# A change to a kernel

A Trainium2 kernel in raw Bass. Each change is traced through the code before it is run; then its result is given, and at the end why.

## The inputs

From the reference program:

~~~python
D_MODEL = 1024
BATCH = 1
SEQ = 512
DEPTH = 1
CONV_CH = D_MODEL
CONV_WIDTH = 31
N_HEADS = 16
HEAD_DIM = 64
ATTN_DIM = N_HEADS * HEAD_DIM
DILATION_GROUPS = ((128, 1), (512, 4), (2048, 16))
ATTN_BLOCK = 128
D_FF = 2816
FFN_CONV_WIDTH = 3
EPS = 1e-6
SPLITS = (2 * CONV_CH, 2 * CONV_CH + ATTN_DIM, 2 * CONV_CH + 2 * ATTN_DIM, 2 * CONV_CH + 3 * ATTN_DIM)
IN_COLS = 2 * CONV_CH + 3 * ATTN_DIM + 2 * D_MODEL
DEPTH_2 = 2
CHUNK = 64
Q_BLOCK = 128
N_MIXERS = 3
HEAD_DIM_2 = D_MODEL // N_HEADS
INNER = N_HEADS * HEAD_DIM_2
IDX_HEADS = 8
IDX_DIM = 64
TOPK_MAX = 256
DIFF_HEADS = N_HEADS // 2
DIFF_DIM = HEAD_DIM_2
ROPE_THETA = 10000.0
LN_EPS = 1e-5
RMS_EPS = 1e-5
ALPHA = (2.0 * DEPTH_2) ** 0.25
BETA = (8.0 * DEPTH_2) ** -0.25
A_IN = 4 * INNER + IDX_HEADS * IDX_DIM + IDX_HEADS + IDX_DIM
B_IN = 4 * INNER
C_IN = 4 * INNER
_drawn_inputs = setup_inputs
def setup_inputs(seed=0):
    out = dict(first_inputs(seed))
    for name, value in second_inputs(seed + 1).items():
        if name != "x":
            out[name + "_2"] = value
    return out
def setup_inputs(seed=0):
    import zlib
    import numpy as np
    out = dict(_drawn_inputs(seed))
    spreads = {}
    factors = {'gate_b': 8.0, 'conv_b': 3.847, 'q_norm_g': 3.914, 'k_norm_g': 3.407, 'ffn_conv_b': 3.867}
    for name, (base, spread) in spreads.items():
        noise = np.random.default_rng([zlib.crc32(name.encode()), seed]).standard_normal(out[name].shape)
        drawn = base * np.exp(spread * noise) if base else spread * noise
        out[name] = __import__('jax').numpy.asarray(drawn.astype(out[name].dtype))
    for name, factor in factors.items():
        out[name] = (out[name] * factor).astype(out[name].dtype)
    return out
~~~

## The kernel

This version passes the check below. Parts that the changes do not touch are left out, as marked.

~~~python
from contextlib import ExitStack
import concourse.bass as bass
import numpy as np
from concourse import mybir
F32 = mybir.dt.float32
F32R = mybir.dt.float32r
ALU = mybir.AluOpType
ACT = mybir.ActivationFunctionType
AX = mybir.AxisListType
P = 128
SEQ = 512
TT = SEQ // P
D = 1024
KT = D // P
HEADS = 16
HD = 64
PAIRS = HEADS // 2
CW = 31
# ... lines 19 to 23 left out
CHUNK = 64
EPS = 1e-6
LN_EPS = 1e-5
ALPHA = 4.0 ** 0.25
SLAB = KT * P
SLOTS = 4
BIG = 1e30
MARK = -3e38
# ... lines 32 to 37 stand in the diff
    ("qk_b", 2), ("v_b", 8), ("stick", 3 * PAIRS - 2), ("out_b", 8),
]
SLAB0, _n = {}, 0
for _name, _count in PHASES:
    SLAB0[_name] = _n
    _n += _count
SLABS = _n
SLAB_END = {name: SLAB0[name] + count for name, count in PHASES}
TILES = [
    ("glu", 16), ("qkv", 20), ("early", 4), ("v_tail", 4), ("conv_out", 8), ("gates", 12), ("attn_out", 8), ("w_out", 8),
    ("up", 2 * FT), ("down", 8), ("idx", 6), ("q2", 8), ("x_idx", 5), ("kv2", 16), ("g2", 8), ("out_a", 8),
    ("qk_b", 2), ("v_b", 8), ("stick", 3 * PAIRS - 2), ("out_b", 8),
]
TILE0, _n = {}, 8
for _name, _count in TILES:
    TILE0[_name] = _n
# ... lines 54 to 67 left out
def quarters(fill, first):
    at, out = 4 * first, {}
    for i, row in enumerate(fill):
# ... lines 71 to 75 left out
B_QUARTERS, B_SLABS = quarters(B_FILL, B_EARLY)
A_GATES = [(0, 0), (1, 4), (0, 1), (0, 2), (1, 5), (0, 3), (0, 4), (1, 6), (0, 5), (0, 6), (1, 7), (0, 7)]
assert A_SLABS == 16 - A_EARLY == len(A_GATES) and B_SLABS == 8
def slabs_done(table, i, q):
    return [n for n, part in table[i, q] if part == 3]
PROB_AT = [0, P, 3 * P, 6 * P]
PT_BLOCKS = 13
# ... lines 83 to 90 stand in the diff
              cos=TT * 32, sin=TT * 32)
SMALL = dict(ln_g=KT, ln_b=KT, g1=KT, gate_b=2 * KT, conv_b=KT, conv_g=KT, qg=1, kg=1, g2=KT, conv_w=KT * CW,
             fw=2 * FT * FCW, fb=2 * FT)
def columns(widths):
    at, out = 0, {}
    for name, w in widths.items():
        out[name] = slice(at, at + w)
        at += w
    return out, at
C_AT, C_W = columns(CONSTS)
S_AT, S_W = columns(SMALL)
def program(nc, x, wstream, consts, small, lnv, out):
    with ExitStack() as ctx:
        def fixed(name, shape, dt=F32):
            return ctx.enter_context(nc.sbuf_tensor(name, shape, dt))
        sems = {}
        def sem(name):
            if name not in sems:
                sems[name] = ctx.enter_context(nc.semaphore(name))
            return sems[name]
        PSUM = ctx.enter_context(nc.psum_tensor("PSUM", [P, 8, SEQ], F32))
        W_HI = fixed("W_HI", [P, SLOTS, SLAB], F32R)
# ... lines 113 to 131 stand in the diff
        with nc.sbuf_tensor("O_HI", [P, TT, D], F32R) as O_HI:
            with nc.sbuf_tensor("O_LO", [P, TT, D], F32R) as O_LO:
                pass
        QKV = tmp("QKV", [P, 3, TT, D])
        with nc.sbuf_tensor("HEAD_BIAS", [P, 2, SEQ], F32) as HEAD_BIAS:
            pass
        with nc.sbuf_tensor("TRIANGLE", [P, 3, P], F32R) as TRIANGLE:
            with nc.sbuf_tensor("REST_EVEN", [P, 2, 3 * P], F32) as REST_EVEN:
                pass
        MASK = tmp("MASK", [P, MB_W])
        conv = scope.enter_context(ExitStack())
# ... lines 143 to 149 stand in the diff
        QK_SQ = conv.enter_context(nc.sbuf_tensor("QK_SQ", [P, 2, D], F32))
        CONV_HI = conv.enter_context(nc.sbuf_tensor("CONV_HI", [P, KT, SEQ], F32R))
        CONV_SQ = CONV_IN[:, :, 0:SEQ]
        conv.close()
        att = scope.enter_context(ExitStack())
        def attention_buffer(name, shape, dt=F32):
            return att.enter_context(nc.sbuf_tensor(name, shape, dt))
# ... lines 157 to 166 left out
        att.close()
        ix = scope.enter_context(ExitStack())
        def index_buffer(name, shape, dt=F32):
            return ix.enter_context(nc.sbuf_tensor(name, shape, dt))
# ... lines 171 to 181 left out
        ix.close()
        stick = scope.enter_context(ExitStack())
        def stick_buffer(name, shape, dt=F32):
            return stick.enter_context(nc.sbuf_tensor(name, shape, dt))
        STICK_QK_HI = stick_buffer("STICK_QK_HI", [P, 2, 2, SEQ], F32R)
        STICK_QK_LO = stick_buffer("STICK_QK_LO", [P, 2, 2, SEQ], F32R)
        STICK_V = stick_buffer("STICK_V", [P, TT, 2, P], F32R)
        STICK_V_PARTS = STICK_V[:, :, :, :].rearrange("p t h (a d) -> p t (h a) d", d=HD)
        STICK_V_HI, STICK_V_LO = STICK_V_PARTS[:, :, 0:4:3, :], STICK_V_PARTS[:, :, 1:3, :]
        LOW_PRODUCTS = stick_buffer("LOW_PRODUCTS", [P, SEQ])
        TAKEN = stick_buffer("TAKEN", [P, 2, 10 * P])
        REST_ODD = stick_buffer("REST_ODD", [P, 2, SEQ])
        with nc.sbuf_tensor("NORM_GAINS", [P, 2, D], F32) as NORM_GAINS:
            pass
        WT_HI = stick_buffer("WT_HI", [P, 2, PT_BLOCKS, P], F32R)
        WT_LO = stick_buffer("WT_LO", [P, 2, PT_BLOCKS, P], F32R)
        norm_stats = stick_buffer("norm_stats", [P, TT, 2, 6])
        mean_var = stick_buffer("mean_var", [P, TT, 2])
        stick.close()
        scope.close()
# ... lines 202 to 209 stand in the diff
        def rest(q):
            return REST_ODD if q % 2 else REST_EVEN
        def wt_block(wt, q):
            return wt[:, 0:2, q:4 * q + 1:3, :]
        def wt_turned(q):
            n = (q + 1) * P
            if q < 2:
# ... lines 217 to 222 left out
        def o_part(k):
            return slice(k * P, (k + 1) * P)
# ... lines 225 to 227 left out
        w_neg, slab_done = sem("w_neg"), sem("slab_done")
        tile_free = sem("tile_free")
        def cst(name):
            return CONST[:, C_AT[name]]
        def sml(name):
            return SMALLS[:, S_AT[name]]
        ident = cst("ident")
        st_q, st_k = qscale[:, 0:1], sml("kg")
# ... lines 236 to 243 left out
        def after(eng, name, count):
            if count > 0:
                eng.wait_ge(sem(name), count)
        def pair_turns(eng, pair):
            for i in range(PAIRS):
                pair(i, i % 2, first=i == 0, last=i == PAIRS - 1)
        block = ctx.enter_context(nc.Block())
        @block.sync
        def _(sp):
            for t in range(TT):
                sp.dma_start(X_TOKENS[:, t, :], x[t * P:(t + 1) * P, :]).then_inc(x_in[t], 16)
            sp.dma_start(CONST[:, :], consts).then_inc(const_in, 16)
            sp.dma_start(SMALLS[:, :], small).then_inc(const_in, 16)
            sp.wait_ge(tile_free, TILE0["attn_out"] + 8)
            sp.dma_start(RESIDUAL, x.rearrange("(t p) d -> p t d", p=P)).then_inc(sem("res_in"), 16)
            for t in range(TT):
                parts = 2 if t == TT - 1 else 1
                for n in range(parts):
                    c = slice(n * D // parts, (n + 1) * D // parts)
                    sp.wait_ge(sem("normed"), TT + t + n + 1)
                    sp.dma_start(out[t * P:(t + 1) * P, c], RESIDUAL[:, t, c]).then_inc(sem("stored"), 16)
            sp.wait_ge(sem("stored"), 16 * (TT + 1))
        @block.gpsimd
        def _(pool):
            def remainder(n):
# ... lines 269 to 276 left out
                pool.dma_start(W_LO[:, r, :], wstream[n], accum_op=ALU.add).then_inc(w_lo_in[r], 16)
            pool.memset(zero[:, :], 0.0).then_inc(sem("filled"), 1)
# ... lines 279 to 286 left out
        def _(pe):
# ... lines 288 to 293 left out
            def transpose_x(name, src, ready):
                for t in range(TT):
                    pe.wait_ge(*ready(t))
# ... lines 297 to 300 left out
            def turn_scaled(scaled, free):
                for c in range(2):
                    if c:
                        pe.wait_ge(tile_free, free)
# ... lines 305 to 313 left out
            def f_phase(name, ready, hi=lambda k: X_HI[:, k, :], lo=lambda k: X_LO[:, k, :], upper=0, wide=False):
                s0, t0 = SLAB0[name], TILE0[name]
                def turn(i, first):
                    for j in range(4):
# ... lines 318 to 320 left out
                        if wide:
                            pe.wait_ge(tile_free, t0 + max(0, 4 * i + j - 7))
                        else:
                            pe.wait_ge(tile_free, t0 - upper if first else t0 + 4 * i + j - 3)
# ... lines 325 to 334 left out
            def t_half(bank, s0, kts, hi, lo, free, ready=None, tokens=None, aside=None, slabs=None):
                pe.wait_ge(tile_free, free)
                banks = bank if isinstance(bank, tuple) else range(bank, bank + TT)
                def products(n, t):
                    s = (s0 + n) % SLOTS
                    for kk in range(2):
                        k = 2 * n + kk
                        if ready and t == 0:
                            ready(k)
                        a, w = slice(t * P, (t + 1) * P), slice(kk * SEQ, (kk + 1) * SEQ)
                        lh, ll = (hi[:, t, o_part(k)], lo[:, t, o_part(k)]) if hi is O_HI else (hi[:, k, a], lo[:, k, a])
                        mm = mm3(PSUM[:, banks[t], :], lh, ll, W_HI[:, s, w], W_LO[:, s, w], k == 0, k == kts - 1)
                    return mm
                def slab(n):
                    s = (s0 + n) % SLOTS
                    slab_ready(s0 + n)
                    for kk in range(2):
                        k = 2 * n + kk
                        if ready:
                            ready(k)
                        for t in range(TT):
                            a, w = slice(t * P, (t + 1) * P), slice(kk * SEQ, (kk + 1) * SEQ)
                            lh, ll = (hi[:, t, o_part(k)], lo[:, t, o_part(k)]) if hi is O_HI else (hi[:, k, a], lo[:, k, a])
                            mm = mm3(PSUM[:, banks[t], :], lh, ll, W_HI[:, s, w], W_LO[:, s, w], k == 0, k == kts - 1)
                    mm.then_inc(slab_done, 1)
                for n in slabs or range(kts // 2 - (2 if tokens else 0)):
                    if aside and n == aside[0]:
                        aside[1]()
                    slab(n)
                if tokens:
                    for t in range(TT):
                        for n in (kts // 2 - 2, kts // 2 - 1):
                            if t == 0:
                                slab_ready(s0 + n)
                            mm = products(n, t)
                            if t == TT - 1:
                                mm.then_inc(slab_done, 1)
                        if t < TT - 1:
                            mm.then_inc(sem(tokens), 1)
            def t_phase(name, ready=None, kts=KT, hi=X_HI, lo=X_LO, first_bank=0, ahead=0, tokens=None, aside=None):
                s0, t0, n = SLAB0[name], TILE0[name], kts // 2
                t_half(first_bank, s0, kts, hi, lo, t0 - ahead, ready)
                t_half(4 - first_bank, s0 + n, kts, hi, lo, t0, tokens=tokens, aside=aside)
            def t_loop(name, turns):
                s0, t0 = SLAB0[name], TILE0[name]
                pe.wait_ge(tile_free, t0)
# ... lines 381 to 383 left out
            def slab_quarter(n, part, s0, bank, free):
                s = (s0 + n) % SLOTS
                if part == 0:
                    slab_ready(s0 + n)
                    pe.wait_ge(tile_free, free)
                for k in range(2 * part, 2 * part + 2):
                    w = slice(k * P, (k + 1) * P)
                    mm = mm3(PSUM[:, bank, :], W_HI[:, s, w], W_LO[:, s, w], X_HI[:, k, :], X_LO[:, k, :],
                             k == 0, k == KT - 1)
                if part == 3:
                    mm.then_inc(slab_done, 1)
            def softmax_attention(a, name, table, early):
                s0, t0 = SLAB0[name], TILE0[name]
                def fill(i, q):
                    for n, part in table[i, q]:
                        slab_quarter(n, part, s0, SLAB_BANK, t0 + (n - 1 if early and n == early else n))
# ... lines 400 to 407 left out
                def scores(i, q):
                    par, n, c = i % 2, (q + 1) * P, slice(q * P, (q + 1) * P)
                    if q == 0:
                        after(pe, f"{a}_qk_lo", 2 * i + 2)
                    after(pe, f"{a}_biased", 2 * (4 * i + q) - 2)
                    for part in range(3):
                        l, r = (QK_LO if part == 2 else QK_HI), (QK_LO if part == 1 else QK_HI)
                        for h in range(2):
                            d = slice(h * HD, (h + 1) * HD)
                            mm = pe.matmul(PSUM[:, SCORE_BANK[q % 2][h], 0:n], l[d, par, 0, c], r[d, par, 1, 0:n],
                                           start=part == 0, stop=part == 2)
                    mm.then_inc(sem(f"{a}_scores"), 1)
# ... lines 420 to 438 left out
                def turn_inverse(i):
                    after(pe, f"{a}_spread", i + 1)
                    after(pe, f"{a}_o", i)
                    if early:
                        pe.wait_ge(tile_free, t0 + early)
# ... lines 444 to 446 left out
                def values(i):
# ... lines 448 to 450 left out
                    for h in range(2):
                        for kb in range(TT):
                            r = slice(4 * kb, 3 * kb + 4)
                            mm = mm3(PSUM[:, OUT_BANK, kb * P:], V_HI[:, kb, h, :], V_LO[:, kb, h, :],
                                     PT_HI[:, h, r, :].rearrange("p b q -> p (b q)"),
                                     PT_LO[:, h, r, :].rearrange("p b q -> p (b q)"),
                                     h == 0 and kb == 0, h == 1 and kb == TT - 1)
                    mm.then_inc(sem(f"{a}_pv"), 1)
                for n in range(early):
                    for part in range(4):
                        slab_quarter(n, part, s0, (SLAB_BANK, OUT_BANK)[n], t0)
# ... lines 462 to 466 left out
                for i in range(PAIRS):
                    scores(i, 0)
                    if i:
                        turn_p(i - 1, 2)
                    fill(i, 0)
                    scores(i, 1)
# ... lines 473 to 475 left out
                    fill(i, 1)
                    scores(i, 2)
                    fill(i, 2)
# ... lines 479 to 482 left out
                    scores(i, 3)
                    turn_p(i, 0)
                    turn_p(i, 1)
                    fill(i, 3)
                turn_p(PAIRS - 1, 2)
                fill(PAIRS, 0)
                turn_p(PAIRS - 1, 3)
                turn_inverse(PAIRS - 1)
                fill(PAIRS, 1)
                values(PAIRS - 1)
            def stick_attention():
# ... lines 494 to 500 stand in the diff
                        after(pe, "c_qk_lo", 2 * i + 2)
                    after(pe, "c_taken", 4 * i + q)
                    for part in range(3):
                        l, r = (STICK_QK_LO if part == 2 else STICK_QK_HI), (STICK_QK_LO if part == 1 else STICK_QK_HI)
                        for h in range(2):
                            d = slice(h * HD, (h + 1) * HD)
                            pe.matmul(PSUM[:, STICK_SCORE_BANK[h], 0:n], l[d, par, 0, c], r[d, par, 1, 0:n],
                                      start=part == 0, stop=False, skip_group_check=True)
                    for half in range(2):
                        for h in range(2):
                            d, at = slice(h * HD, (h + 1) * HD), q * P + half * HD
                            mm = pe.matmul(PSUM[:, STICK_SCORE_BANK[h], at:at + HD], TRIANGLE[d, 1 + half, :], TRIANGLE[d, 0, d],
                                           start=False, stop=half == 1, skip_group_check=True)
                    mm.then_inc(sem("c_scores"), 1)
                def turn_w(i, q):
                    after(pe, "c_weights", 4 * i + q + 1)
                    after(pe, "c_wt_lo", 4 * i + (0, 0, 2, 3)[q])
                    for h in range(2):
                        bank, at = (TURN_BANK[q], h * (q + 1) * P) if q < 2 else (TURN_BANK[h], 0)
                        for kb in range(q + 1):
                            k = PROB_AT[q] + kb * P
                            mm = pe.transpose(PSUM[:, bank, at + kb * P:at + (kb + 1) * P], TAKEN[:, h, k:k + P], ident)
                    mm.then_inc(sem("c_wturned"), 1)
# ... lines 524 to 544 stand in the diff
                    if i:
                        turn_w(i - 1, 3)
                    fill(i, 1)
                    scores(i, 2)
                    fill(i, 2)
                    if i:
                        values(i - 1)
                    turn_w(i, 0)
                    turn_w(i, 1)
                    scores(i, 3)
                    fill(i, 3)
                turn_w(PAIRS - 1, 2)
                s0, t0 = SLAB0["out_b"], TILE0["out_b"]
# ... lines 558 to 568 stand in the diff
            f_phase("glu", x_ready("n1"))
            t_loop("qkv", 2)
            t_half(0, SLAB0["qkv"] + 16, KT, X_HI, X_LO, TILE0["qkv"] + 12)
            for n in range(A_EARLY):
                for part in range(4):
                    slab_quarter(n, part, SLAB0["early"], 4 + n, TILE0["early"] - 4)
            pe.wait_ge(tile_free, TILE0["early"])
            pe.wait_ge(sem("conv_sum"), KT - 1)
            pe.matmul(PSUM[:, 0, :], cst("ones"), CONV_SQ[:, 0, :], start=True, stop=True).then_inc(sem("conv_ms"), 1)
            t_half(4, SLAB0["v_tail"], KT, X_HI, X_LO, TILE0["v_tail"])
            f_phase("conv_out", lambda k: pe.wait_ge(sem("conv_lo"), k + 1), lambda k: CONV_HI[:, k, :],
                    lambda k: CONV_LO[:, k, :], upper=4)
            pe.wait_ge(tile_free, TILE0["gates"])
            softmax_attention("a", "gates", A_QUARTERS, 0)
            f_phase("attn_out", lambda k: pe.wait_ge(sem("a_ol"), k + 1), lambda k: O_HI[:, :, o_part(k)],
                    lambda k: O_LO[:, :, o_part(k)], wide=True)
            t_phase("w_out", x_ready("mix"), ahead=4, tokens="w_out_token")
            turn_scaled(TT, TILE0["up"])
            f_phase("up", x_ready("n2"))
            def turn_residual(ks, bank, ready):
                pe.wait_ge(tile_free, ready)
                for t in range(TT):
                    for k in ks:
                        mm = pe.transpose(PSUM[:, bank + k - ks[0], t * P:(t + 1) * P], RESIDUAL[:, t, k * P:(k + 1) * P], ident)
                        if t == TT - 1:
                            mm.then_inc(sem("x_turned"), 1)
            t_phase("down", lambda k: pe.wait_ge(sem("u_lo"), k + 1 + CREDIT), FT, FFN_HI, FFN_LO, first_bank=4,
                    tokens="down_token", aside=(4, lambda: turn_residual(range(0, 4), 4, TILE0["down"] + 4)))
            s0, t0 = SLAB0["idx"], TILE0["idx"]
            t_half(4, s0, KT, X_HI, X_LO, t0 - 4, x_ready("n3", 3),
                   aside=(1, lambda: turn_residual(range(4, 8), 0, TILE0["down"] + 8)))
            s, n = (s0 + 4) % SLOTS, IH + HD
            slab_ready(s0 + 4)
            for k in range(KT):
                w = slice(k * n, (k + 1) * n)
# ... lines 604 to 606 left out
            s0, t0, i0 = SLAB0["q2"], TILE0["q2"], TILE0["idx"]
            t_half(4, s0, KT, X_HI, X_LO, i0 + 4)
            pe.wait_ge(tile_free, i0 + 5)
            for t in range(TT):
                mm = pe.transpose(PSUM[:, 1, t * n:(t + 1) * n], INDEX_KW_T[0:n, t * P:(t + 1) * P],
                                  CONST[0:n, C_AT["ident"].start:C_AT["ident"].start + n])
            mm.then_inc(sem("i_kw"), 1)
            t_half(0, s0 + 4, KT, X_HI, X_LO, t0)
            pe.wait_ge(tile_free, TILE0["x_idx"])
# ... lines 616 to 622 left out
            pe.wait_ge(tile_free, TILE0["x_idx"] + 5)
# ... lines 624 to 632 left out
            t_phase("out_a", lambda k: pe.wait_ge(sem("b_ol"), k + 1), hi=O_HI, lo=O_LO, tokens="out_a_token")
            turn_scaled(2 * TT, TILE0["qk_b"])
            ready = x_ready("n4", 1)
# ... lines 636 to 651 left out
        def _(act):
# ... lines 653 to 658 left out
            def root_mean_squares(src, scratch, nth, ready):
                for t in range(TT):
                    act.wait_ge(*ready(t))
# ... lines 662 to 666 left out
            def load_root_table():
                act.activation(warm[:, :], zero[:, :], ACT.Sqrt).then_inc(sem("warmed"), 1)
            def copy_tokens(name, j0, turns=None, first_bank=0):
                s0 = SLAB0[name]
                turns = turns or PHASE_SLABS[name] // 8
                for i in range(0, turns):
                    for c in range(2):
                        act.wait_ge(slab_done, s0 + 8 * i + 4 * c + 4)
                        for t in range(TT):
                            dst = QKV[:, bass.ds(i + j0, 1), t, c * SEQ:(c + 1) * SEQ]
                            bank = (first_bank + 4 * c) % 8 + t
                            act.activation(dst, PSUM[:, bank:bank + 1, :], ACT.Copy).then_inc(tile_free, 1)
            def attention(a, sq, sk, name, table, early):
# ... lines 680 to 697 left out
                def pt_hi(i, q, h=None):
# ... lines 699 to 706 left out
                    act.activation(dst, src, ACT.Copy).then_inc(sem(f"{a}_pt_hi"), 1)
# ... lines 708 to 713 left out
                def inverse_t(i):
                    after(act, "a_iturned", i + 1)
                    after(act, "a_o", i)
                    act.activation(INVERSE[:, :], PSUM[:, OUT_BANK, :], ACT.Copy).then_inc(sem("a_it"), 1)
                def out_hi(i):
                    after(act, f"{a}_o", i + 1)
                    act.activation(O_HI[:, :, o_part(i)], QKV[:, 1, :, o_part(i)], ACT.Copy).then_inc(sem(f"{a}_oh"), 1)
                def gate(n):
                    act.wait_ge(slab_done, s0 + n + 1)
                    if a == "a":
                        half, tile = A_GATES[n]
                        if half:
                            act.activation(GATE_B[:, tile, :], PSUM[:, SLAB_BANK, :], ACT.Tanh, scale=0.5,
                                           bias=half_gate_b[:, KT + tile:KT + tile + 1]).then_inc(tile_free, 1)
                        else:
                            after(act, "a_gated", tile)
                            act.activation(GATE_TANH[:, 0, :], PSUM[:, SLAB_BANK, :], ACT.Tanh, scale=0.5,
                                           bias=half_gate_b[:, tile:tile + 1]).then_inc(tile_free, 1)
# ... lines 732 to 802 left out
            def negate(n):
                r = n % SLOTS
                act.wait_ge(w_hi_in[r], 16 * (n // SLOTS + 1))
                act.activation(W_LO[:, r, :], W_HI[:, r, :].bitcast(F32), ACT.Copy, scale=-1.0).then_inc(sem("w_neg_act"), 1)
            s0 = SLAB0["glu"]
            for i in range(0, 4):
                for m in range(2):
                    n, tile = s0 + 4 * i + 2 * m, bass.ds(2 * i + m, 1)
                    act.wait_ge(slab_done, n + 1)
                    act.activation(CONV[:, tile, :], PSUM[:, 2 * m:2 * m + 1, :], ACT.Sigmoid).then_inc(tile_free, 1)
# ... lines 813 to 817 left out
            def conv_square(k):
                act.wait_ge(sem("conv_step"), 2 * CW * (k // 2 + 1))
# ... lines 820 to 831 left out
            def conv_silu():
# ... lines 833 to 838 left out
                for k in range(KT):
                    act.wait_ge(sem("conv_silu"), k + 1)
                    act.activation(CONV_HI[:, k, :], CONV[:, k, :], ACT.Copy).then_inc(sem("conv_hi"), 1)
            act.wait_ge(sem("half_bias"), 1)
            for n in range(A_EARLY):
                act.wait_ge(slab_done, SLAB0["early"] + n + 1)
                act.activation(GATE_B[:, n, :], PSUM[:, 4 + n, :], ACT.Tanh, scale=0.5,
                               bias=half_gate_b[:, KT + n:KT + n + 1]).then_inc(tile_free, 1)
            conv_silu()
            act.wait_ge(slab_done, SLAB0["v_tail"] + 4)
            for t in range(TT):
                act.activation(QKV[:, 2, t, SEQ:], PSUM[:, 4 + t, :], ACT.Copy).then_inc(tile_free, 1)
# ... lines 851 to 859 left out
            for k in range(KT):
                act.wait_ge(sem("mixed"), k + 1)
                act.activation(X_HI[:, k, :], GATE_A[:, k, :], ACT.Copy, scale=0.5).then_inc(sem("x_hi"), 1)
# ... lines 863 to 884 left out
            for k in range(KT):
                act.wait_ge(sem("x_turned"), X_TURNS["n3"] + k + 1)
                act.activation(X_HI[:, k, :], PSUM[:, (k + 4) % KT, :], ACT.Copy).then_inc(sem("x_hi"), 1)
            s0 = SLAB0["idx"]
            act.wait_ge(slab_done, s0 + 4)
            for t in range(TT):
                act.activation(INDEX_Q[:, t, :], PSUM[:, 4 + t, :], ACT.Copy).then_inc(tile_free, 1)
            act.wait_ge(slab_done, s0 + 5)
            act.activation(INDEX_KW_T[0:IH + HD, :], PSUM[0:IH + HD, 0, :], ACT.Copy).then_inc(tile_free, 1)
            act.wait_ge(sem("i_kw"), 1)
            act.activation(INDEX_KW[:, :, :], PSUM[:, 1, 0:TT * (IH + HD)].rearrange("p (t n) -> p t n", t=TT),
                           ACT.Copy).then_inc(tile_free, 1)
            copy_tokens("q2", 0, first_bank=4)
            for k in range(TT + 1):
                act.wait_ge(sem("i_turned"), k + 1)
                dst = INDEX_Q_T[:, k, :] if k < TT else INDEX_K_T[:, :]
                act.activation(dst, PSUM[:, k, :], ACT.Copy).then_inc(tile_free, 1)
# ... lines 902 to 919 left out
            def stick_qk_hi(i, j, slab, bank):
                act.wait_ge(slab_done, slab + 1)
                after(act, "c_scores", 4 * i - 4)
                act.activation(STICK_QK_HI[:, i % 2, j, :], PSUM[:, bank, :], ACT.Copy, scale=(HD ** -0.5, 1.0)[j])\
                    .then_inc(sem("c_qk_hi"), 1)
            for j in range(2):
                stick_qk_hi(0, j, SLAB0["qk_b"] + j, j)
            act.wait_ge(tile_free, TILE0["v_b"])
            copy_tokens("v_b", 2, first_bank=4)
            s0 = SLAB0["stick"]
            def taken(i, q):
# ... lines 931 to 934 left out
                act.activation(rest(q)[:, :, 0:n], z, ACT.Sigmoid, scale=-1.0).then_inc(sem("c_left"), 1)
                after(act, "c_wturned", u - 3)
                act.activation(TAKEN[:, :, at:at + n], z, ACT.Sigmoid).then_inc(sem("c_taken"), 1)
            def wt_hi(i, q):
                after(act, "c_wturned", 4 * i + q + 1)
                after(act, "c_pv", i)
                act.activation(wt_block(WT_HI, q), wt_turned(q), ACT.Copy).then_inc(sem("c_wt_hi"), 1)
            def stick_v_hi(i):
                after(act, "c_pv", i)
                act.activation(STICK_V_HI, QKV[:, 2, :, o_part(i)].rearrange("p t (h d) -> p t h d", d=HD), ACT.Copy)\
                    .then_inc(sem("c_v_hi"), 1)
            def low_products(i):
                after(act, "c_pv", i + 1)
# ... lines 948 to 954 stand in the diff
            def slabs(i, q):
                for n in slabs_done(STICK_QUARTERS, i, q):
                    pair, kind = (n // 3, n % 3) if n < 3 * PAIRS - 3 else (PAIRS - 1, 2)
                    if kind < 2:
                        stick_qk_hi(pair + 1, kind, s0 + n, STICK_SLAB_BANK[n % 2])
                    else:
                        act.wait_ge(slab_done, s0 + n + 1)
# ... lines 962 to 973 stand in the diff
                slabs(i, 1)
                taken(i, 2)
                slabs(i, 2)
                if i:
                    low_products(i - 1)
                wt_hi(i, 0)
                wt_hi(i, 1)
# ... lines 981 to 983 left out
                slabs(i, 3)
# ... lines 985 to 991 left out
        def _(dve):
            def lo_x(name, scale):
                for k in range(KT):
                    dve.wait_ge(sem("x_hi"), X0[name] + k + 1)
                    dve.scalar_tensor_tensor(X_LO[:, k, :], PSUM[:, k, :],
                                             scale[:, k:k + 1] if scale is not None else 1.0,
                                             X_HI[:, k, :].bitcast(F32), ALU.mult, ALU.subtract)\
# ... lines 999 to 1002 left out
            def rms_scale(src, dst, nth, t):
                dve.wait_ge(sem("root"), TT * nth + t + 1)
                dve.reciprocal(row_ms[:, 4 + t:5 + t], row_ms[:, 4 + t:5 + t]).then_inc(sem("inv_root"), 1)
                dve.wait_ge(sem("inv_root"), TT * nth + t + 1)
                dve.tensor_scalar(dst[:, t, :], src[:, t, :], row_ms[:, 4 + t:5 + t], None, ALU.mult)\
# ... lines 1008 to 1014 left out
            def add_residual(name, c, t, first_bank=0):
# ... lines 1016 to 1018 left out
                dve.tensor_tensor(r, PSUM[:, bank, :], r, ALU.add).then_inc(tile_free, 1)
            def attention(a, sq, sk, bias, name, table, early):
                t0 = TILE0[name]
                def head_bias(i):
                    after(dve, "a_biased", 8 * i)
                    for h in range(2):
                        dve.scalar_tensor_tensor(HEAD_BIAS[:, h, :], cst("dist"), cst("slopes")[:, 2 * i + h:2 * i + h + 1],
                                                 cst("nlnw"), ALU.mult, ALU.add).then_inc(sem("a_hb"), 1)
                def qk_lo(i):
                    for j, s in enumerate((sq, sk)):
                        after(dve, f"{a}_qk_hi", 2 * i + j + 1)
                        dve.scalar_tensor_tensor(QK_LO[:, i % 2, j, :], PSUM[:, TURN_BANK[j], :], s,
                                                 QK_HI[:, i % 2, j, :].bitcast(F32),
                                                 ALU.mult, ALU.subtract).then_inc(sem(f"{a}_qk_lo"), 1)
# ... lines 1033 to 1065 left out
                def gate(n):
                    if a == "a":
# ... lines 1068 to 1070 left out
                        dve.wait_ge(tile_free, t0 + n + 1)
                        g = GATE_A[:, tile, :]
                        dve.scalar_tensor_tensor(g, GATE_TANH[:, 0, :], 1.0, g, ALU.add, ALU.mult).then_inc(sem("a_gated"), 1)
# ... lines 1074 to 1083 left out
                def inverse_gate(i):
                    after(dve, "b_iturned", i + 1)
                    after(dve, "b_gated", i + 1)
                    dve.tensor_tensor(INVERSE[:, :], PSUM[:, OUT_BANK, :], GATE_A[:, i, :], ALU.mult).then_inc(sem("b_it"), 1)
                def output(i):
                    after(dve, f"{a}_pv", i + 1)
                    after(dve, f"{a}_it", i + 1)
                    dve.scalar_tensor_tensor(QKV[:, 1, :, o_part(i)], PSUM[:, OUT_BANK, :].rearrange("p (t q) -> p t q", q=P),
                                             0.5 if a == "b" else 1.0, INVERSE[:, :].rearrange("p (t q) -> p t q", q=P),
                                             ALU.mult, ALU.mult).then_inc(sem(f"{a}_o"), 1)
# ... lines 1094 to 1149 left out
            def rope(src, heads, cos, sin, n):
# ... lines 1151 to 1160 left out
                dve.tensor_tensor(a, v, c, ALU.mult).then_inc(step, 1)
                dve.tensor_tensor(b, v, s, ALU.mult).then_inc(step, 1)
# ... lines 1163 to 1165 left out
            def layer_part(name, nth, c, t):
# ... lines 1167 to 1169 left out
                dve.scalar_tensor_tensor(r, r, ALPHA, PSUM[:, bank, :], ALU.mult, ALU.add).then_inc(tile_free, 1)
                dve.wait_ge(tile_free, f0 + 4 * c + t + 1)
                dve.bn_stats(norm_stats[:, t, c, :], r).then_inc(sem("stats"), 1)
            def layer_variance(nth, t):
# ... lines 1174 to 1176 left out
                dve.tensor_scalar(mean_var[:, t, 1:2], mean_var[:, t, 1:2], LN_EPS, None, ALU.add).then_inc(sem("variance"), 1)
# ... lines 1178 to 1194 left out
            dve.memset(eps[:, :], EPS).then_inc(sem("filled"), 1)
            dve.memset(CONV_IN[:, :, 0:CW - 1], 0.0).then_inc(sem("padded"), 1)
# ... lines 1197 to 1199 left out
            dve.tensor_scalar(half_gate_b[:, :], sml("gate_b"), 0.5, None, ALU.mult).then_inc(sem("half_bias"), 1)
# ... lines 1201 to 1208 left out
            for i in range(0, KT // 2):
                dve.wait_ge(tile_free, TILE0["glu"] + 4 * i + 4)
                for m in range(2):
                    v, g = CONV_IN[:, bass.ds(2 * i + m, 1), CW - 1:], CONV[:, bass.ds(2 * i + m, 1), :]
                    dve.tensor_tensor(v, v, g, ALU.mult).then_inc(sem("glu_mul"), 1)
                for tap in range(CW):
                    for m in range(2):
# ... lines 1216 to 1218 left out
                        if tap == 0:
                            b = SMALLS[:, bass.ds(2 * i + (S_AT["conv_b"].start + m), 1)]
                            dve.wait_ge(sem("glu_mul"), 2 * i + m + 1)
                            dve.tensor_scalar(acc, src, w, b, ALU.mult, ALU.add).then_inc(step, 1)
                        else:
                            dve.wait_ge(step, 2 * CW * i + 2 * tap + m - 1)
                            dve.scalar_tensor_tensor(acc, src, w, acc, ALU.mult, ALU.add).then_inc(step, 1)
# ... lines 1226 to 1228 left out
            def head_squares(j, tiles=range(TT)):
                dve.wait_ge(tile_free, TILE0["qkv"] + 8 * j + 8)
                for t in tiles:
# ... lines 1232 to 1237 left out
                    dve.tensor_reduce(head_ms[:, n, :], QK_SQ[:, n % 2, :].rearrange("p (h e) -> p h e", e=HD),
                                      AX.X, ALU.add).then_inc(sem("q_ss"), 1)
# ... lines 1240 to 1246 left out
            for k in range(KT):
                dve.tensor_tensor(CONV[:, k, :], CONV[:, k, :], CONV_ROOT[:, 1, :], ALU.mult).then_inc(sem("conv_scaled"), 1)
# ... lines 1249 to 1257 left out
            dve.tensor_scalar(st_q, sml("qg"), -(HD ** -0.5), None, ALU.mult).then_inc(sem("q_inv"), 1)
# ... lines 1259 to 1261 left out
            for j in range(2):
                for t in range(TT):
                    v = QKV[:, j, t, :].rearrange("p (h e) -> p h e", e=HD)
                    dve.tensor_tensor(v, v, dup(head_ms[:, j * TT + t, :], HD), ALU.mult).then_inc(sem("q_normal"), 1)
# ... lines 1266 to 1272 left out
            for k in range(KT):
# ... lines 1274 to 1278 left out
                dve.tensor_tensor(g, g, GATE_B[:, k, :], ALU.add).then_inc(sem("mixed"), 1)
# ... lines 1280 to 1327 left out
            dve.wait_ge(tile_free, TILE0["idx"] + 4)
            for t in range(TT):
                rope(INDEX_Q[:, t, :], IH, trig("cos", t), trig("sin", t), t).then_inc(sem("rope_step"), 1)
            dve.wait_ge(tile_free, TILE0["idx"] + 6)
# ... lines 1332 to 1340 left out
            dve.tensor_scalar(INDEX_W[:, :, :], INDEX_KW[:, :, 0:IH], IH ** -0.5, None, ALU.mult).then_inc(sem("i_w"), 1)
            dve.memset(MASK[:, :], 0.0).then_inc(sem("i_w"), 1)
            dve.wait_ge(sem("i_w"), 2)
            for qb in range(1, 4):
                a = MB_AT[qb] + qb * P
                dve.tensor_scalar(MASK[:, a:a + P], cst("chunk"), -1.0, None, ALU.mult).then_inc(sem("i_w"), 1)
            dve.wait_ge(sem("i_w"), 5)
            give(dve, "i_acc")
            for u in range(3 * IH):
# ... lines 1350 to 1353 left out
                dve.scalar_tensor_tensor(acc, INDEX_RELU[:, u % 4, 0:(qb + 1) * P], INDEX_W[:, qb, h:h + 1], acc, ALU.mult,
                                         ALU.add).then_inc(sem("i_acc"), 1)
# ... lines 1356 to 1369 left out
            dve.tensor_scalar(MASK[:, :], MASK[:, :], MARK, BIG, ALU.not_equal, ALU.mult).then_inc(sem("masked"), 1)
            dve.wait_ge(tile_free, TILE0["kv2"] + 8)
# ... lines 1372 to 1380 left out
            def scaled(t):
                inverse_deviation(1, t)
                dve.tensor_scalar(X_TOKENS[:, t, :], RESIDUAL[:, t, :], mean_var[:, t, 0:1], mean_var[:, t, 1:2],
                                  ALU.subtract, ALU.mult).then_inc(sem("x_scaled"), 1)
# ... lines 1385 to 1399 left out
            def stick_qk_lo(i, j, bank):
                after(dve, "c_qk_hi", 2 * i + j + 1)
                dve.scalar_tensor_tensor(STICK_QK_LO[:, i % 2, j, :], PSUM[:, bank, :], (HD ** -0.5, 1.0)[j],
                                         STICK_QK_HI[:, i % 2, j, :].bitcast(F32), ALU.mult, ALU.subtract)\
                    .then_inc(sem("c_qk_lo"), 1)
                after(dve, "c_qk_lo", 2 * i + j + 1)
                dve.sem_inc(tile_free, 1)
            for j in range(2):
                stick_qk_lo(0, j, j)
            dve.tensor_copy(TRIANGLE[:, 0, :], ident).then_inc(sem("c_tables"), 1)
            dve.tensor_copy(TRIANGLE[:, 1:3, :], cst("nbig").rearrange("p (h q) -> p h q", h=2)).then_inc(sem("c_tables"), 1)
            def weights(i, q):
# ... lines 1412 to 1414 left out
                for h in range(2):
                    dve.tensor_tensor_scan(r[:, h, n - 1::-1], r[:, h, n - 1::-1], zero[:, 0:1].to_broadcast([P, n]), 1.0,
                                           ALU.mult, ALU.add).then_inc(sem("c_rest"), 1)
# ... lines 1418 to 1420 left out
                dve.tensor_tensor(w, w, r[:, :, 1:n], ALU.mult).then_inc(sem("c_weights"), 1)
            def wt_lo(i, q):
                after(dve, "c_wt_hi", 4 * i + q + 1)
                dve.tensor_tensor(wt_block(WT_LO, q), wt_turned(q), wt_block(WT_HI, q).bitcast(F32), ALU.subtract)\
                    .then_inc(sem("c_wt_lo"), 1)
            def stick_v_lo(i):
                after(dve, "c_v_hi", i + 1)
                dve.tensor_tensor(STICK_V_LO, QKV[:, 2, :, o_part(i)].rearrange("p t (h d) -> p t h d", d=HD),
                                  STICK_V_HI.bitcast(F32), ALU.subtract).then_inc(sem("c_v_lo"), 1)
            def slabs(i, q):
                for n in slabs_done(STICK_QUARTERS, i, q):
                    pair, kind = (n // 3, n % 3) if n < 3 * PAIRS - 3 else (PAIRS - 1, 2)
                    if kind < 2:
                        stick_qk_lo(pair + 1, kind, STICK_SLAB_BANK[n % 2])
                    else:
                        after(dve, "c_gate", pair + 1)
                        g = GATE_A[:, pair, :]
                        dve.tensor_tensor(g, PSUM[:, STICK_SLAB_BANK[n % 2], :], g, ALU.mult).then_inc(sem("c_gated"), 1)
                        after(dve, "c_gated", pair + 1)
                        dve.sem_inc(tile_free, 1)
            def stick_output(i):
# ... lines 1442 to 1448 stand in the diff
                dve.tensor_tensor(QKV[:, 1, :, o_part(i)], LOW_PRODUCTS[:, :].rearrange("p (t q) -> p t q", q=P),
                                  GATE_A[:, i, :].rearrange("p (t q) -> p t q", q=P), ALU.mult).then_inc(sem("c_o"), 1)
            def stick_out_lo(i):
# ... lines 1452 to 1466 stand in the diff
                slabs(i, 2)
                if i:
                    stick_output(i - 1)
                wt_lo(i, 0)
                wt_lo(i, 1)
                weights(i, 3)
                if i:
                    stick_out_lo(i - 1)
                slabs(i, 3)
            stick_v_lo(PAIRS - 1)
# ... lines 1477 to 1480 left out
            for t in range(TT):
                layer_part("out_b", 2, 0, t)
            for t in range(TT):
                layer_part("out_b", 2, 1, t)
# ... lines 1485 to 1513 left out
def weight_stream(i):
# ... lines 1515 to 1518 left out
    stick = np.stack([q[1:], k[1:], g[:-1]], axis=1).reshape(-1, P, SLAB)
# ... lines 1520 to 1560 left out
~~~

## The check

Each version is built for the chip and then run in the instruction-level simulator with its race detector on. The run must end, and the outputs must be finite and agree with the reference within bounds. A version can fail by a data race, a semaphore race, a deadlock, NaN or inf, wrong values, a read of memory that it has not written, or a refusal by the build. The simulator fills memory that was never written with NaN and refuses most reads of bytes that still belong to an earlier tile.

## Change 1, to the kernel above

~~~diff
--- before.py
+++ after.py
@@ -32,6 +32,7 @@
 CREDIT = 8
 SCORE_BANK, TURN_BANK, SLAB_BANK, OUT_BANK = ((0, 1), (2, 3)), (4, 5), 6, 7
 CONV_STEPS = KT * CW
+AREA = 29984
 PHASES = [
     ("glu", 2 * KT), ("qkv", 20), ("early", 4), ("v_tail", 4), ("conv_out", 8), ("gates", 12), ("attn_out", 8), ("w_out", 8),
     ("up", 2 * FT), ("down", FT), ("idx", 5), ("q2", 8), ("kv2", 16), ("g2", 8), ("out_a", 8),
@@ -83,8 +84,12 @@
 MB_AT = {1: 0, 2: 256, 3: 640}
 MB_W = 1152
 STICK_SCORE_BANK, STICK_OUT_BANK, STICK_SLAB_BANK = (0, 1), (2, 3), (6, 7)
-OUT_B_BANKS = (0, 1, 6, 7), (2, 3, 4, 5)
-STICK_FILL = 6 * [[4, 4, 0, 4]] + [[4, 4, 0, 0], [4, 2, 0, 2]]
+OUT_B_BANKS = (0, 1, 2, 3), (4, 5, 6, 7)
+def stick_slab_bank(n):
+    return STICK_SLAB_BANK[n % 2] if n else STICK_OUT_BANK[0]
+def stick_out_bank(i):
+    return STICK_OUT_BANK if i < PAIRS - 1 else STICK_SLAB_BANK
+STICK_FILL = [[4, 2, 2, 4]] + 5 * [[4, 4, 0, 4]] + [[4, 4, 0, 2], [2, 2, 0, 2]]
 STICK_QUARTERS, STICK_SLABS = quarters(STICK_FILL, 0)
 assert STICK_SLABS == 3 * PAIRS - 2
 CONSTS = dict(ident=P, ones=P, dist=SEQ, nlnw=SEQ, slopes=HEADS, chunk=P, nbig=2 * P,
@@ -113,19 +118,6 @@
         W_LO = fixed("W_LO", [P, SLOTS, SLAB], F32R)
         X_HI = fixed("X_HI", [P, KT, SEQ], F32R)
         X_LO = fixed("X_LO", [P, KT, SEQ], F32R)
-        GATE_A = fixed("GATE_A", [P, KT, SEQ])
-        GATE_B = fixed("GATE_B", [P, KT, SEQ])
-        CONST = fixed("CONST", [P, C_W])
-        SMALLS = fixed("SMALLS", [P, S_W])
-        zero = fixed("zero", [P, 1])
-        eps = fixed("eps", [P, 1])
-        warm = fixed("warm", [P, 1])
-        half_gate_b = fixed("half_gate_b", [P, 2 * KT])
-        row_ms = fixed("row_sums", [P, 2 * TT])
-        qscale = fixed("qscale", [P, 1])
-        X_SCALED = GATE_B[:, :, :].rearrange("p k s -> p (k s)").rearrange("p (t d) -> p t d", t=TT)
-        RESIDUAL = GATE_B[:, :, :].rearrange("p k s -> p (k s)").rearrange("p (t d) -> p t d", t=TT)
-        X_TOKENS = GATE_A[:, :, :].rearrange("p k s -> p (k s)").rearrange("p (t d) -> p t d", t=TT)
         scope = ExitStack()
         def tmp(name, shape, dt=F32):
             return scope.enter_context(nc.sbuf_tensor(name, shape, dt))
@@ -143,7 +135,7 @@
         with nc.sbuf_tensor("CONV_IN", [P, KT, SEQ + CW - 1], F32) as CONV_IN:
             pass
         CONV_LO = conv.enter_context(nc.sbuf_tensor("CONV_LO", [P, KT, SEQ], F32R))
-        conv.enter_context(nc.sbuf_tensor("pad", [P, KT, CW - 1], F32))
+        conv.enter_context(nc.sbuf_tensor("pad", [P, KT, CW + 1], F32))
         CONV = conv.enter_context(nc.sbuf_tensor("CONV", [P, KT, SEQ], F32))
         CONV_ROOT = conv.enter_context(nc.sbuf_tensor("CONV_ROOT", [P, 2, SEQ], F32))
         head_ms = conv.enter_context(nc.sbuf_tensor("head_ms", [P, 2 * TT, HEADS], F32))
@@ -202,8 +194,22 @@
         ffn = ExitStack()
         FFN_HI = ffn.enter_context(nc.sbuf_tensor("FFN_HI", [P, FT, SEQ], F32R))
         FFN_LO = ffn.enter_context(nc.sbuf_tensor("FFN_LO", [P, FT, SEQ], F32R))
+        ffn.close()
+        fixed("AREA", [P, AREA])
+        GATE_A = fixed("GATE_A", [P, KT, SEQ])
+        GATE_B = fixed("GATE_B", [P, KT, SEQ])
+        CONST = fixed("CONST", [P, C_W])
+        SMALLS = fixed("SMALLS", [P, S_W])
+        zero = fixed("zero", [P, 1])
+        eps = fixed("eps", [P, 1])
+        warm = fixed("warm", [P, 1])
+        half_gate_b = fixed("half_gate_b", [P, 2 * KT])
+        row_ms = fixed("row_sums", [P, 2 * TT])
+        qscale = fixed("qscale", [P, 1])
+        X_SCALED = GATE_B[:, :, :].rearrange("p k s -> p (k s)").rearrange("p (t d) -> p t d", t=TT)
+        RESIDUAL = GATE_B[:, :, :].rearrange("p k s -> p (k s)").rearrange("p (t d) -> p t d", t=TT)
+        X_TOKENS = GATE_A[:, :, :].rearrange("p k s -> p (k s)").rearrange("p (t d) -> p t d", t=TT)
         FFN_CONV = GATE_A[:, 0:4, :]
-        ffn.close()
         O_T = QKV[:, 0, :, :].rearrange("p t d -> p (t d)").rearrange("p (k s) -> p k s", k=KT)
         def x_tile(buf, k):
             return buf[:, k, :].rearrange("p (t q) -> p t q", q=P)
@@ -494,7 +500,7 @@
                 s0, t0 = SLAB0["stick"], TILE0["stick"]
                 def fill(i, q):
                     for n, part in STICK_QUARTERS[i, q]:
-                        slab_quarter(n, part, s0, STICK_SLAB_BANK[n % 2], t0 + max(n - 1, 0))
+                        slab_quarter(n, part, s0, stick_slab_bank(n), t0 + n - 1 if n else t0 - 4)
                 def scores(i, q):
                     par, n, c = i % 2, (q + 1) * P, slice(q * P, (q + 1) * P)
                     if q == 0:
@@ -524,23 +530,22 @@
                 def values(i):
                     after(pe, "c_wt_lo", 4 * i + 4)
                     after(pe, "c_v_lo", i + 1)
-                    after(pe, "c_o", i)
+                    after(pe, "c_add", 2 * i)
+                    pe.wait_ge(tile_free, t0 + (STICK_SLABS if i == PAIRS - 1 else 1))
                     for h in range(2):
                         for kb in range(TT):
                             r = slice(4 * kb, 3 * kb + 4)
                             for part in (WT_HI, WT_LO):
-                                mm = pe.matmul(PSUM[:, STICK_OUT_BANK[h], kb * P:], STICK_V[:, kb, h, :],
+                                mm = pe.matmul(PSUM[:, stick_out_bank(i)[h], kb * P:], STICK_V[:, kb, h, :],
                                                part[:, h, r, :].rearrange("p b q -> p (b q)"),
                                                start=kb == 0 and part is WT_HI, stop=kb == TT - 1 and part is WT_LO)
                     mm.then_inc(sem("c_pv"), 1)
                 pe.wait_ge(tile_free, t0 - 4)
-                fill(0, 0)
-                pe.wait_ge(tile_free, t0)
                 for i in range(PAIRS):
                     scores(i, 0)
                     if i:
                         turn_w(i - 1, 2)
-                        fill(i, 0)
+                    fill(i, 0)
                     scores(i, 1)
                     if i:
                         turn_w(i - 1, 3)
@@ -558,11 +563,15 @@
                 def ready(k):
                     pe.wait_ge(sem("c_ol"), k + 1)
                 pe.wait_ge(sem("c_taken"), 4 * PAIRS)
-                t_half(OUT_B_BANKS[0], s0, KT, O_HI, O_LO, t0, ready, slabs=(0,))
+                pe.wait_ge(sem("c_add"), 2 * PAIRS - 2)
+                free = TILE0["stick"] + 1
+                t_half(OUT_B_BANKS[0], s0, KT, O_HI, O_LO, free, ready, slabs=(0,))
                 turn_w(PAIRS - 1, 3)
-                t_half(OUT_B_BANKS[0], s0, KT, O_HI, O_LO, t0, ready, slabs=(1,))
+                t_half(OUT_B_BANKS[0], s0, KT, O_HI, O_LO, free, ready, slabs=(1,))
                 values(PAIRS - 1)
-                t_half(OUT_B_BANKS[0], s0, KT, O_HI, O_LO, t0, ready, slabs=(2, 3))
+                t_half(OUT_B_BANKS[0], s0, KT, O_HI, O_LO, free, ready, slabs=(2, 3))
+                pe.wait_ge(sem("c_add"), 2 * PAIRS)
+                pe.wait_ge(sem("c_wt_lo"), 4 * PAIRS)
                 t_half(OUT_B_BANKS[1], s0 + KT // 2, KT, O_HI, O_LO, t0, tokens="out_b_token")
             pe.wait_ge(const_in, 32)
             transpose_x("n1", X_SCALED, lambda t: (sem("x_scaled"), t + 1))
@@ -948,7 +957,7 @@
                 after(act, "c_o", i)
                 for h in range(2):
                     d, other = slice(h * HD, (h + 1) * HD), slice((1 - h) * HD, (2 - h) * HD)
-                    act.activation(LOW_PRODUCTS[d, :], PSUM[other, STICK_OUT_BANK[h], :], ACT.Copy).then_inc(sem("c_low"), 1)
+                    act.activation(LOW_PRODUCTS[d, :], PSUM[other, stick_out_bank(i)[h], :], ACT.Copy).then_inc(sem("c_low"), 1)
             def stick_out_hi(i):
                 after(act, "c_o", i + 1)
                 act.activation(O_HI[:, :, o_part(i)], QKV[:, 1, :, o_part(i)], ACT.Copy).then_inc(sem("c_oh"), 1)
@@ -956,18 +965,17 @@
                 for n in slabs_done(STICK_QUARTERS, i, q):
                     pair, kind = (n // 3, n % 3) if n < 3 * PAIRS - 3 else (PAIRS - 1, 2)
                     if kind < 2:
-                        stick_qk_hi(pair + 1, kind, s0 + n, STICK_SLAB_BANK[n % 2])
+                        stick_qk_hi(pair + 1, kind, s0 + n, stick_slab_bank(n))
                     else:
                         act.wait_ge(slab_done, s0 + n + 1)
-                        act.activation(GATE_A[:, pair, :], PSUM[:, STICK_SLAB_BANK[n % 2], :], ACT.Sigmoid)\
+                        act.activation(GATE_A[:, pair, :], PSUM[:, stick_slab_bank(n), :], ACT.Sigmoid)\
                             .then_inc(sem("c_gate"), 1)
             act.wait_ge(sem("normed"), TT)
-            slabs(0, 0)
             for i in range(PAIRS):
                 taken(i, 0)
                 if i:
                     wt_hi(i - 1, 2)
-                    slabs(i, 0)
+                slabs(i, 0)
                 taken(i, 1)
                 if i:
                     wt_hi(i - 1, 3)
@@ -1431,18 +1439,18 @@
                 for n in slabs_done(STICK_QUARTERS, i, q):
                     pair, kind = (n // 3, n % 3) if n < 3 * PAIRS - 3 else (PAIRS - 1, 2)
                     if kind < 2:
-                        stick_qk_lo(pair + 1, kind, STICK_SLAB_BANK[n % 2])
+                        stick_qk_lo(pair + 1, kind, stick_slab_bank(n))
                     else:
                         after(dve, "c_gate", pair + 1)
                         g = GATE_A[:, pair, :]
-                        dve.tensor_tensor(g, PSUM[:, STICK_SLAB_BANK[n % 2], :], g, ALU.mult).then_inc(sem("c_gated"), 1)
+                        dve.tensor_tensor(g, PSUM[:, stick_slab_bank(n), :], g, ALU.mult).then_inc(sem("c_gated"), 1)
                         after(dve, "c_gated", pair + 1)
                         dve.sem_inc(tile_free, 1)
             def stick_output(i):
                 for h in range(2):
                     d = slice(h * HD, (h + 1) * HD)
                     after(dve, "c_low", 2 * i + h + 1)
-                    dve.tensor_tensor(LOW_PRODUCTS[d, :], PSUM[d, STICK_OUT_BANK[h], :], LOW_PRODUCTS[d, :], ALU.add)\
+                    dve.tensor_tensor(LOW_PRODUCTS[d, :], PSUM[d, stick_out_bank(i)[h], :], LOW_PRODUCTS[d, :], ALU.add)\
                         .then_inc(sem("c_add"), 1)
                 after(dve, "c_add", 2 * i + 2)
                 after(dve, "c_gated", i + 1)
@@ -1452,15 +1460,15 @@
                 after(dve, "c_oh", i + 1)
                 dve.tensor_tensor(O_LO[:, :, o_part(i)], QKV[:, 1, :, o_part(i)], O_HI[:, :, o_part(i)].bitcast(F32),
                                   ALU.subtract).then_inc(sem("c_ol"), 1)
-            slabs(0, 0)
             for i in range(PAIRS):
                 weights(i, 0)
                 if i:
                     wt_lo(i - 1, 2)
-                    slabs(i, 0)
+                slabs(i, 0)
+                if i:
+                    stick_v_lo(i - 1)
                 weights(i, 1)
                 if i:
-                    stick_v_lo(i - 1)
                     wt_lo(i - 1, 3)
                 slabs(i, 1)
                 weights(i, 2)
~~~

### Trace

1. Hunks in order:
   - `AREA = 29984` added.
   - `OUT_B_BANKS` becomes (0,1,2,3),(4,5,6,7). `stick_slab_bank(n)` puts slab 0 in bank 2. `stick_out_bank(i)` puts pair 7's values in banks 6,7. `STICK_FILL` is redistributed.
   - GATE_A, GATE_B, CONST, SMALLS and the small tensors move behind a fixed `AREA`. `pad` grows from CW-1 to CW+1 columns.
   - PE `fill`: slab bank, and free count `t0 + n - 1 if n else t0 - 4`.
   - PE `values`: `c_add` and `tile_free` waits replace `c_o`. `fill(0, 0)` and `pe.wait_ge(tile_free, t0)` before the loop go, and `fill(i, 0)` runs for every i.
   - out_b: free count TILE0["stick"]+1, plus `c_add` and `c_wt_lo` waits.
   - ACT and DVE: the same bank functions, `slabs(i, 0)` inside the loop, `stick_v_lo(i - 1)` earlier.

2. Space. W_HI, W_LO, X_HI and X_LO take 4*16384 = 65536 bytes, so the scoped base is 65536. AREA is 119936 bytes.
   - Conv: QKV 49152 + MASK 4608 = 53760. CONV_LO 16384 + pad 8*32*4 = 1024 gives 17408, which covers CONV_IN's 17344. Adding CONV 16384, CONV_ROOT 4096, head_ms 512, QK_SQ 8192 and CONV_HI 16384 gives 116736.
   - Stick: 53760 + 8192*2 + 4096 + 2048 + 10240 + 4096 + 13312*2 + 192 + 32 = 117472.
   - FFN: 2*22*2048 = 90112.
   
   All three are below 119936. The attention and index buffers, and part of CONSTS, are on left-out lines, so the full total cannot be formed. On the printed lines nothing in the area reaches GATE_A.

3. Names. Do GATE_A or CONST get used before the move's new place? The printed lines between old and new positions only define scoped tensors, and `FFN_CONV = GATE_A[:, 0:4, :]` comes after. That closes.

4. Fill table. Totals are 12 + 5*12 + 10 + 6 = 88 quarters = 22 slabs = 3*8-2, so the assert holds.
   - i=0: slab 0 at q0; slab 1 half at q1 and half at q2; slab 2 at q3.
   - i=3: slabs 9, 10 and 11 at q0, q1, q3.
   - i=6: 18, 19, and half of 20. i=7: the rest of 20 at q0, 21 split over q1 and q3.
   
   Pair 1's q/k slabs 0,1 end at (0,2), ahead of `scores(1, 0)`. Gate 6 (slab 20) ends at (7,0), ahead of `stick_output(6)` at (7,2). Gate 7 ends at (7,3). The orders agree on PE, ACT and DVE.

5. Slab banks for n >= 1. Slab n waits t0+n-1, so slabs 0..n-2 are released, and its bank 6+n%2 was last used by slab n-2. Slab 1 (bank 7) waits t0, slab 2 (bank 6) waits t0+1, slab 21 (bank 7) waits t0+20. These close.

6. Slab 0 and the first scores. Who held banks 0, 1 and 2 just before? ACT runs `copy_tokens("v_b", 2, first_bank=4)`. In it, `bank = (first_bank + 4 * c) % 8 + t`, after `act.wait_ge(slab_done, s0 + 8 * i + 4 * c + 4)`.
   - c=0 reads banks 4,5,6,7, raising `tile_free` from t0-8 to t0-4.
   - c=1 reads banks 0,1,2,3, raising it from t0-4 to t0.
   
   Here t0 = TILE0["stick"], eight tiles after TILE0["v_b"], and ACT waits `tile_free` >= TILE0["v_b"] before the copies. So `tile_free` >= t0-4 says that banks 4..7 are read and says nothing about banks 0..3.

7. What does PE now wait for? Printed sequence: `pe.wait_ge(tile_free, t0 - 4)`, then `for i in range(PAIRS): scores(i, 0)`. The removed lines held `pe.wait_ge(tile_free, t0)`.
   - `scores(0, 0)` waits `c_qk_lo` >= 2, which comes from `stick_qk_lo(0, j)`, before the v_b copies. `after(pe, "c_taken", 0)` issues nothing, because `after` only waits for counts above 0.
   - Its matmuls write `STICK_SCORE_BANK` = banks 0 and 1 with `start=True`.
   
   At `tile_free` = t0-4, ACT has still to read bank 0 (c=1, t=0) and bank 1 (c=1, t=1).

8. Does some other wait order them? ACT's c=1 copies wait for `slab_done` of v_b's eighth slab, so the earlier PE writes precede those reads. The reverse direction, read before the new write, was carried by `tile_free` >= t0 only. ACT's `taken(0, 0)` comes later on ACT's own queue and holds back only `scores(0, 1)`. PE's v_b code is on left-out lines, but ACT's bank order and the tile counts are printed. A PE wait for t0 there would make both the printed t0-4 wait and the removed wait pointless. No printed line closes it.

9. Slab 0 meets the same gap. `slab_quarter(0, 0, ...)` waits t0-4 and writes bank 2, which ACT's c=1, t=2 copy releases only at t0-1. Nothing between `scores(0, 0)` and `fill(0, 0)` waits for ACT. `scores(0, 1)` waits `c_taken` >= 1, but by then slab 0 has been written. PE is issuing while ACT has four 512-column copies to do. The Trainium skill's PSUM page says that a TensorE write and a ScalarE read in one bank and quadrant are not arbitrated: the collision raises an error and the colliding reads mostly return wrong data.

10. Remaining places.
   - `values(0)` writes banks 2,3 at `tile_free` >= t0+1, after slab 0's DVE release. Later pairs wait `c_add` >= 2i, after the DVE reads. ACT's reads come before those through `c_low`.
   - `values(7)` waits t0+22, so banks 6,7 are free.
   - out_b's first half needs `c_taken` 32 (banks 0,1 read) and `c_add` 14 (banks 2,3 read). The second half waits `c_add` 16 (banks 6,7) and `c_wt_lo` 32 (banks 4,5).
   - k=4..7 of the first half come after `values(7)`, so `c_ol` = 8 is reachable and no cycle appears.
   - `stick_v_lo(i - 1)` moves earlier on DVE, and its `c_v_hi` wait depends on ACT work gated by `c_pv`. That count needs at most `values(i - 2)`, which PE issues an iteration earlier, so this closes.

11. Weighing. The bank and space rework is consistent elsewhere. The first scores and slab 0 enter banks 0, 1 and 2 on a count that covers banks 4..7 only, while ACT still has to copy v_b's second half out of them. The missing order holds on every schedule, and a race detector would meet it before any comparison of values. The forecast is a data race in PSUM.

Verdict before the run: it fails with a data race (chance of passing: 8 in 100).

### Result

The version failed with a data race.

~~~text
PsumBankConflict: PSUM bank conflict (core 0): Activation READ(PSUM) and the earlier PE WRITE(PSUM) both use PSUM bank 0, partitions 0-31, and nothing orders them: the earlier instruction is PE instruction #6290 and engine Activation is only synchronized with PE instructions through #6281.
Prior Instruction I-8511 :  PE Matmult out=[dt.float32@PSUM_set+64:[[4096, 128], [1, 64]]] in=[dt.float32r@TRIANGLE_set:[[384, 64], [1, 64]], dt.float32r@TRIANGLE_set+256:[[384, 64], [1, 128]]] start_tensor_calc=False stop_tensor_calc=True tile_size=(64, 128) tile_position=(0, 0) 
Current Instruction I-11561 : ACT Activation wait:S[slab_done]>=201 out=[dt.float32@QKV_set+8704:[[12288, 128], [1, 512]]] in=[dt.float32@PSUM_set:[[4096, 128], [1, 512]], 0, 1, 0] func=ActivationFunctionType.Copy  update:S[tile_free]++1
~~~

## Trying a fix

Steps 6 to 9 found this. PE #6290 is the TRIANGLE matmul of `scores(0, 0)` in bank 0; the Activation, waiting `slab_done` >= 201, is v_b's second-half copy. Banks 0 and 1 need `t0 - 2`; slab 0's bank 2, the same slip, needs `t0 - 1`.

~~~diff
--- before.py
+++ after.py
@@ -501,5 +501,5 @@
                 def fill(i, q):
                     for n, part in STICK_QUARTERS[i, q]:
-                        slab_quarter(n, part, s0, stick_slab_bank(n), t0 + n - 1 if n else t0 - 4)
+                        slab_quarter(n, part, s0, stick_slab_bank(n), t0 + n - 1 if n else t0 - 1)
                 def scores(i, q):
                     par, n, c = i % 2, (q + 1) * P, slice(q * P, (q + 1) * P)
@@ -541,5 +541,5 @@
                                                start=kb == 0 and part is WT_HI, stop=kb == TT - 1 and part is WT_LO)
                     mm.then_inc(sem("c_pv"), 1)
-                pe.wait_ge(tile_free, t0 - 4)
+                pe.wait_ge(tile_free, t0 - 2)
                 for i in range(PAIRS):
                     scores(i, 0)
~~~

ACT raises `tile_free` in bank order, so t0-2 covers its reads of banks 0 and 1, and t0-1 that of bank 2. Bank 3 is written by `values(0)` only after t0+1. The copies need no later PE work, so no cycle arises. The remaining risk is a hidden second fault in the moved buffers or in out_b's new banks, whose readers are partly left out; a pass is likelier. Chance of passing: 82 in 100.

The patched version deadlocked.

~~~text
DeadlockException: Deadlock detected!
simulate(): machine quiescent with 39 timeline(s) still parked — deadlock:
  core 0 I-11925: parked on SemWait { wait: SyncWait { sync_type: semaphore, id: 174, ant_name: Some("c_pv"), wait_mode: sem_ge_imm, wait_value: Some(8), wait_reg: None }, receive_overhead_ns: 4 }
  core 0 I-1369: parked on SemWait { wait: SyncWait { sync_type: semaphore, id: 114, ant_name: Some("slab_done"), wait_mode: sem_ge_imm, wait_value: Some(226), wait_reg: None }, receive_overhead_ns: 8 }
  core 0 I-14807: parked on SemWait { wait: SyncWait { sync_type: semaphore, id: 223, ant_name: Some("c_low"), wait_mode: sem_ge_imm, wait_value: Some(15), wait_reg: None }, receive_overhead_ns: 7 }
  core 0 I-14809: parked on DeviceAcquire { device: Engine { engine: DVE, component: WAIT_STAGE }, role: OTHER, parts: DeviceParts { mask: 65535, mode: 0 } }
[cut]
~~~

### A second try, on top of the first

The first fault no longer shows; a second one that it hid does. The message is cut. Its waits for `c_pv` 8 and `c_low` 15 match `low_products(7)` and `stick_output(7)`, so `values(7)` never finished. `values` reads the `t0` of `stick_attention` when called, and `s0, t0 = SLAB0["out_b"], TILE0["out_b"]` rebinds it before `values(PAIRS - 1)`. The change's new wait then asks for TILE0["out_b"] + 22, which is TILE0["stick"] + 44. DVE has brought only TILE0["stick"] + 22, and `out_b` adds at most 8, after `values(7)`. Step 10 read the count as the stick base. The repair names that base inside `values`; `fill` is not called after the rebinding, and the last `t_half` means the new `t0`.

~~~diff
--- before.py
+++ after.py
@@ -532,5 +532,5 @@
                     after(pe, "c_v_lo", i + 1)
                     after(pe, "c_add", 2 * i)
-                    pe.wait_ge(tile_free, t0 + (STICK_SLABS if i == PAIRS - 1 else 1))
+                    pe.wait_ge(tile_free, TILE0["stick"] + (STICK_SLABS if i == PAIRS - 1 else 1))
                     for h in range(2):
                         for kb in range(TT):
~~~

With the stick base, `values(7)` waits for all 22 releases, which DVE posts by `slabs(7, 3)` without needing `values(7)`; then `c_low`, `c_add` and `c_ol` can follow. Earlier pairs keep their count. The remaining risk lies past this point, in out_b: its tail uses banks 0..3 and 4..7 through partly left-out readers. The printed waits cover those banks, so a pass is likely. Chance of passing: 86 in 100.

The patched version passed the check.

The run confirms both causes: with the stick base in `values`, the deadlock is gone. The printed part of the deadlock message shows no wait on `tile_free`, so the unreachable count is read from the code and borne out by this pass. The patch cures both faults and keeps the change, since banks 0 and 1 wait for t0-2 and bank 2 for t0-1, the counts at which ACT has read them. It gives up the start at t0-4. Slab 0's wait was not tested alone, and the patched version was not run on a chip.

## Why change 1 failed

The rule of the race, stated by the message and by the Trainium skill's PSUM page, is that two engines on one bank and quadrant must be ordered. Before the change slab 0's own count, `t0 + max(n - 1, 0)`, and then `pe.wait_ge(tile_free, t0)` supplied that order for the first scores, and slab 0 sat in bank 6, whose v_b read t0-4 covers. A chip would likely be harmed: by that page nothing arbitrates, and ACT would read wrong values or overwritten v_b.

The rule of the deadlock comes from Python: a nested function looks up an enclosing variable when it is called, not when it is defined. Before the change `values` waited only on semaphores by name and did not use `t0`, so the later rebinding could not reach it. An unsatisfiable wait is among the causes of a hang in the Trainium skill's page on debugging hangs, so a chip would likely hang there too.

The trace in hindsight. Steps 6 and 7 decided the race: the tile counts per bank, and the removed wait.

Step 10 missed the second fault. Its "`values(7)` waits t0+22, so banks 6,7 are free" takes `t0` as the stick base, but the call comes after `t0` is rebound to `out_b`. No cycle of waits was needed to stop the kernel: the count could not be reached. The step's "`c_ol` = 8 is reachable" is false for the same reason, since pair 7's output needs `values(7)`. Step 11's "The bank and space rework is consistent elsewhere" falls with it.

Step 8 overstates with "holds back only `scores(0, 1)`": every later `scores` also waits a larger `c_taken` count, and `out_b` waits 32. The conclusion stands, since none of these precedes `scores(0, 0)`. Its argument that a wait for t0 in the v_b code would make two other waits pointless carries no weight: before the change slab 0's own wait for t0 already made both redundant. It also left PE's v_b code open; the first message settles that no order existed.

Step 9, "Nothing between `scores(0, 0)` and `fill(0, 0)` waits for ACT", rests on a left-out line: `slab_ready` is not printed. The message names bank 0, and the patched version mends both waits, so no run showed the bank 2 fault alone; it stays likely.

Step 5's "its bank 6+n%2 was last used by slab n-2" is false for slabs 1 and 2: there is no slab -1, and slab 0 sits in bank 2. Banks 7 and 6 were last held by v_b, whose reads t0-4 covers, so the step still closes.

The sums in steps 2 and 4 recount correctly, but step 2 wrongly calls part of `CONSTS` left out: the diff prints its first line and the listing its second.

To carry over. When a change removes or lowers a counted wait, list which PSUM banks each value of the count releases and compare them with the banks that the instructions after it use, up to the next wait that covers them. When it adds a counted wait inside a nested function, check what the base of the count is bound to at every call.
